# A change to a kernel

A Trainium2 kernel in raw Bass. Each change is traced through the code before it is run; then its result is given, and at the end why.

## The inputs

From the reference program:

~~~python
D_MODEL = 1024
BATCH = 1
SEQ = 512
DEPTH = 1
SB_HEADS = 8
SB_HEAD_DIM = 64
SB_WIDTH = SB_HEADS * SB_HEAD_DIM
SB_BLOCK = 128
GLA_HEADS = 4
GLA_DK = 64
GLA_DV = 128
GLA_KW = GLA_HEADS * GLA_DK
GLA_VW = GLA_HEADS * GLA_DV
GLA_RANK = 16
GLA_TAU = 16.0
GLA_CHUNK = 64
D_FF = 2816
CONV_WIDTH = 3
EPS = 1e-6
IN_SIZES = (SB_WIDTH, SB_WIDTH, SB_WIDTH,
            GLA_KW, GLA_KW, GLA_VW, GLA_VW,
            GLA_RANK,
            D_MODEL, D_MODEL)
IN_TOTAL = sum(IN_SIZES)
DEPTH_2 = 2
N_MIXERS = 2
N_A_LAYERS = (DEPTH_2 + 1) // 2
N_B_LAYERS = DEPTH_2 // 2
CHUNK = 128
GATE_WIDTH = D_MODEL
GATE_GROUPS = 8
GATE_GROUP_DIM = GATE_WIDTH // GATE_GROUPS
WINDOW_DILATIONS = ((128, 1), (512, 4), (2048, 16))
N_DIL_GROUPS = len(WINDOW_DILATIONS)
ATT_HEADS = 8
HEAD_DIM = 64
ATT_WIDTH = ATT_HEADS * HEAD_DIM
N_BUCKETS = 32
MAX_EXACT = N_BUCKETS // 2
REL_MAX_DISTANCE = max(w for w, _ in WINDOW_DILATIONS)
D_FF_2 = 4 * D_MODEL
NEG_INF = -1e30
def setup_inputs(seed=0):
    out = dict(first_inputs(seed))
    for name, value in second_inputs(seed + 1).items():
        if name != "x":
            out[name + "_2"] = value
    return out
def setup_inputs(seed=0):
    import zlib
    import numpy as np
    out = dict(_drawn_inputs(seed))
    spreads = {}
    factors = {'b_gate': 8.0,
     'b_alpha': 2.968,
     'gla_norm_g': 6.777,
     'norm_ffn_g': 3.176,
     'conv_b': 8.0,
     'a_ln_g_2': 2.889,
     'a_ln_b_2': 7.053}
    for name, (base, spread) in spreads.items():
        noise = np.random.default_rng([zlib.crc32(name.encode()), seed]).standard_normal(out[name].shape)
        drawn = base * np.exp(spread * noise) if base else spread * noise
        out[name] = __import__('jax').numpy.asarray(drawn.astype(out[name].dtype))
    for name, factor in factors.items():
        out[name] = (out[name] * factor).astype(out[name].dtype)
    return out
~~~

## The kernel

This version passes the check below. Parts that the changes do not touch are left out, as marked.

~~~python
import math
from contextlib import ExitStack
import numpy as np
import concourse.bass as bass
from concourse import mybir
F32 = mybir.dt.float32
F32R = mybir.dt.float32r
ALU = mybir.AluOpType
ACT = mybir.ActivationFunctionType
AX = mybir.AxisListType.X
P = 128
T = 512
# ... lines 13 to 37 left out
GLA_UNITS = [e for e in GLA_PLAN if e[0] in ("q", "k", "va", "vb", "gate")]
N_GLA, N_SB = len(GLA_UNITS), 24
SB_R, SB_G, SB_Q, SB_V, SB_PAIR = 3, 4, 6, 8, 6
STREAM = [("ga", 1), ("gla", N_GLA), ("sb", N_SB), ("branch", 8), ("wout", 8), ("ffin", 2 * KF), ("ffout", 3 * KD),
          ("cgv", 8), ("cgu", 8), ("cgout", 8),
          ("up00", 16), ("down00", 16), ("up01", 16), ("down01", 16),
          ("dil", 36), ("dilout", 4),
          ("up10", 16), ("down10", 16), ("up11", 16), ("down11", 16)]
U0 = {}
NU = 0
for _name, _n in STREAM:
    U0[_name] = NU
    NU += _n
A0 = {}
NA = 0
for _name, _n in [("ga", 1), ("gla", N_GLA), ("sb", N_SB), ("branch", 16), ("wout", 8), ("ffin", 2 * KF), ("ffout", 8),
                  ("cgu", 8), ("cgout", 8), ("up00", 16), ("down00", 8), ("up01", 16), ("down01", 8),
                  ("dil", 36), ("dilout", 12), ("up10", 16), ("down10", 8), ("up11", 16), ("down11", 8)]:
    A0[_name] = NA
    NA += _n
X_SPLITS = ["wout", "ffout", "cgout", "down01", "dilout"]
SQUARES = ["start", "wout", "ffout", "cgout", "down01", "dilout", "down11"]
NORMS = [n for n in SQUARES if n != "ffout"]
X0 = {n: KD * (i + 1) for i, n in enumerate(X_SPLITS)}
S0 = {n: KD * (i + (i > SQUARES.index("ffout"))) for i, n in enumerate(SQUARES)}
N0 = {n: i for i, n in enumerate(NORMS)}
R0 = {}
_n = 0
for _name, _c in [("ogla", 4), ("osb", 4), ("y", 8), ("ffin", KF), ("v", 4), ("ug", 8), ("up00", 16), ("up01", 16),
                  ("dilo", 4), ("up10", 16), ("up11", 16)]:
    R0[_name] = _n
    _n += _c
G_MIX, G_FFN, G_FIN, G_MIX2, G_MLP2, G_FIN2, G_BG = 0, 1, 2, 3, 5, 7, 8
C_CONV = 80
C_BA = C_CONV + 4 * KF
C_GG = C_BA + 2
C_LNG = C_GG + 4
C_LNB = C_LNG + KD
NP = C_LNB + KD
G_X1 = -(-NP // KD)
G_C1 = G_X1 + 1
START_BANKS = {1: 2, 2: 3}
WARM = 3
START_WEIGHTS = {0: 0, 1: 1}
BRANCH_BANKS = (0, 5, 6, 1)
CG_BANKS = (2, 3, 4, 5), (0, 1, 2, 3)
CGU_BANKS = (6, 7)
SPATIAL_BEHIND = {3: (0,), 4: (1, 2), 5: (3, 4), 6: (5, 6), 7: (7,)}
CO = {0: 0, 1: 512, 3: 896, 2: 1024}
ZO = {3: 0, 2: 512, 0: 896, 1: 1024}
CW = 1280
LOGIT = 512
DEN, NMAX, ROW = 2 * DH, 2 * DH + 2, 2 * DH + 4
TICKS = 4
STEPS = 32
DIL_UNITS = 36
LOGITS_AT, TURN_AT, SUMS_AT = {}, {}, {}
V_TURN_AT, V_SPLIT_AT = {}, {}
RESCALE_AT, WEIGHTS_AT = {}, {}
for _p in range(4):
    _d, _l = TICKS * (9 * _p + 6) - 1, TICKS * (9 * _p + 9)
    for _s in range(4):
        _n = 8 * _p + _s
        LOGITS_AT[_d + 3 * _s], TURN_AT[_d + 3 * _s + 2], SUMS_AT[_d + 3 * _s + 5] = _n, _n, _n
        _n += 4
        if _p < 3:
            LOGITS_AT[_l + 5 * _s + 1], TURN_AT[_l + 5 * _s + 3], SUMS_AT[_l + 5 * _s + 5] = _n, _n, _n
        else:
            LOGITS_AT[_l + (-2, -1, 1, 2)[_s]], TURN_AT[_l + (0, 1, 3, 4)[_s]], SUMS_AT[_l + 2 + _s] = _n, _n, _n
    for _o in range(3):
        _k = TICKS * (9 * _p + 3 * (_o + 1))
        V_TURN_AT[_k + (1 if _k < TICKS * DIL_UNITS else 0)] = 3 * _p + _o
        V_SPLIT_AT[_k + (2 if _k < TICKS * DIL_UNITS else 0)] = 3 * _p + _o
    RESCALE_AT[_l + (18 if _p < 3 else 4)] = _p
    WEIGHTS_AT[_l + (19 if _p < 3 else 5)] = _p
OUT_TURN_AT = {64: 0, 100: 1, 137: 2}
OUT_SPLIT_AT = {65: 0, 101: 1, 138: 2}
PART_AT = {TICKS * DIL_UNITS + _m: _m for _m in range(8)}
OUT_HI_AT = {148: 0, 150: 1, 151: 2}
OUT_LO_AT = {149: 0, 150: 1}
PART_BANKS = {4: 7, 5: 3, 6: 4, 7: 5}
LAST_PARTS = (0, 1, 4, 5, 2, 6, 3, 7)
UP_BANKS = {0: 2, 1: 6, 4: 3, 5: 4}
UP_FIRST, UP_PAIR = 8, 3
THIRD_BANK = 3
DIL_BANK = 4
OUT_BANKS = (2, 3)
LAST_TICK = TICKS * DIL_UNITS + KD + 1
HEAD_ROWS = slice(0, 64), slice(64, 128)
def step_of(n):
    return n // 8, n // 4 % 2, n % 4
def at(base, i=None, step=0):
    return base if i is None else i * step + base
class Chain:
    def __init__(self, eng, sem):
        self.eng, self.sem, self.n, self.i, self.step = eng, sem, 0, None, 0
    def __call__(self, ins):
        self.n += 1
        ins.then_inc(self.sem, 1)
        self.eng.wait_ge(self.sem, at(self.n, self.i, self.step))
    def loop(self, i, step, start=0):
        self.n -= start * step
        self.i, self.step, self.first = i, step, self.n
    def end(self, turns):
        assert self.n == self.first + self.step, (self.n - self.first, self.step)
        self.n = self.first + self.step * turns
        self.i = None
def build(nc, wst, xT, prm, cst, wup, wsT, bs, rb, onehot, fdram, out):
    es = ExitStack()
    with es:
        def sb(name, shape, dt=F32, st=es):
            return st.enter_context(nc.sbuf_tensor(name, shape, dt))
        def sem(name):
            return es.enter_context(nc.semaphore(name))
        raw = sb("raw", [P, 2, UT * P])
        whi = sb("whi", [P, SLOTS, UT * P], F32R)
        wlo = sb("wlo", [P, SLOTS, UT * P], F32R)
        h = sb("h", [P, KD, T])
        xhi = sb("xhi", [P, KD, T], F32R)
        xlo = sb("xlo", [P, KD, T], F32R)
        par = sb("par", [P, 224])
        con = sb("con", [P, 2, P])
        ident, ones = con[:, 0, :], con[:, 1, :]
        onesr = sb("onesr", [P, P], F32R)
        rbc = sb("rbc", [P, T])
        with ExitStack() as m1:
            osr = sb("osr", [P, 4, T], F32R, m1)
        with ExitStack() as m1:
            ssr = sb("ssr", [P, 2, T], F32R, m1)
        sq = sb("sq", [P, 2, T])
        rtmp = sb("rtmp", [P, T])
        ssum = sb("ssum", [P, T])
        few = sb("few", [P, 32])
        eps, eps2, rtok, rtk = few[:, 0:1], few[:, 1:2], few[:, 4:8], few[:, 8:16]
        PS = es.enter_context(nc.psum_tensor("ps", [P, 8 * T], F32))
        def bank(b, n=1):
            return PS[:, b * T:(b + n) * T]
        with ExitStack() as m1:
            o_gla = sb("o_gla", [P, 4, T], F32, m1)
            with ExitStack() as m:
                sq8 = sb("sq8", [P, KD, T], F32, m)
            gate_a = sb("gate_a", [P, KD, T], F32, m1)
            with ExitStack() as m:
                ga = sb("ga", [16, T], F32, m)
                wu = sb("wu", [16, 2 * P], F32, m)
                smask = sb("smask", [P, T], F32, m)
                gf = sb("gf", [P, 4, T], F32, m)
                gst = sb("gst", [P, 8, P], F32, m)
                gatt = sb("gatt", [P, 2, T], F32, m)
                gt = sb("gt", [P, 8, T], F32, m)
# ... lines 188 to 211 left out
            gs = sb("gs", [P, T], F32, m)
            ssum2 = sb("ssum2", [P, T], F32, m)
        with ExitStack() as m:
            wsr = sb("wsr", [P, 2, KD, P], F32R, m)
            wsf = sb("wsf", [P, KD, P], F32, m)
            bsb = sb("bsb", [P, KD, P], F32, m)
            rtm = sb("rtm", [P, 2, T], F32, m)
            vt = sb("vt", [P, NT, D], F32, m)
            vr = sb("vr", [P, 2, NT, D], F32R, m)
            ugh = sb("ugh", [P, KD, T], F32R, m)
            with ExitStack() as m2:
                uf = sb("uf", [P, KD, T], F32, m2)
            ugl = sb("ugl", [P, KD, T], F32R, m)
            st6 = sb("st6", [P, NT, 2, 6], F32, m)
            mv = sb("mv", [P, NT, 4], F32, m)
        with ExitStack() as m:
            mh = sb("mh", [P, 2, 16, T], F32R, m)
            mr = sb("mr", [P, 2, T], F32, m)
            ms = sb("ms", [P, 2, T], F32, m)
        with ExitStack() as m:
            oA = sb("oA", [P, NT, 4, ROW], F32, m)
            oB = sb("oB", [P, NT, 4, ROW], F32, m)
            oP = sb("oP", [P, NT, 4, ROW], F32, m)
            dqk = sb("dqk", [P, 3, 4, T], F32R, m)
            dvt = sb("dvt", [P, 3, 2, T], F32R, m)
            mtmp = sb("mtmp", [P, 2, T], F32, m)
            dvf = sb("dvf", [P, T], F32, m)
            dl = sb("dl", [P, 2, 2, 256], F32, m)
            cAB = sb("cAB", [P, 4, NT, 4, 2], F32, m)
            sb("behind_mlp", [P, 36 * T - 3 * NT * 4 * ROW - 23 * T - NT * 32], F32, m)
            with ExitStack() as m2:
                bias_a = sb("bias_a", [P, 4, LOGIT], F32, m2)
            orm = sb("orm", [P, 2, 2, T], F32R, m)
            bias_b = sb("bias_b", [P, 4, LOGIT], F32, m)
            dp = sb("dp", [P, 2, 2, 256], F32, m)
            dpt = sb("dpt", [P, 2, 2, 512], F32R, m)
            fsb = dp[0:8, :, :, :].rearrange("p a b c -> p (a b c)")
            with ExitStack() as m2:
                ohs = sb("ohs", [33, 24 + 4 * 256], F32, m2)
            oro = sb("oro", [P, 2, T], F32R, m)
            orr = [oro, orm[:, 0, :, :], orm[:, 1, :, :], dqk[:, 1, 0:2, :]]
        def gate(f):
            return gate_a[:, f, :] if f < KD else gate_b[:, f - KD, :]
        def ogla_pair(k):
            if k < 2:
                return sqk[:, 2 * k, :], sqk[:, 2 * k + 1, :]
            return osr[:, 2 * (k - 2), :], osr[:, 2 * (k - 2) + 1, :]
        def stick(x):
            return stk[:, x, :]
        def keep(x):
            return stk[:, 3 + x, :]
        def stick_and_keep(x, c):
            return stk[:, x:x + 4:3, c]
        def weights_pair(x):
            return (sw[:, 2, :], sw[:, 5, :]) if x == 0 else (sw[:, 3, :], sw[:, 4, :])
        def turned_bank(p, x):
            return bank(5, 3) if x and p < 3 else bank(2, 3)
        def products_bank(p):
            return bank(2 if p < 3 else 7)
        def bias_of(p):
            return (bias_a if p < 2 else bias_b)[:, 2 * (p % 2):2 * (p % 2) + 2, :]
        def part_bank(m):
            return bank(PART_BANKS.get(m, (A0["dilout"] + m) % 2))
        def up_bank(m):
            return bank(UP_BANKS.get(m, (A0["up10"] + m) % 2))
        def half_cols(half):
            return slice(half * T // 2, (half + 1) * T // 2)
        def half_bank(half):
            return bank((A0["down11"] + KD - 1 + half) % 2)[:, 0:T // 2]
        def half_tiles(half):
            return range(half * NT // 2, (half + 1) * NT // 2)
        def out_pair(j):
# ... lines 284 to 289 stand in the diff
        def step_out(n):
            p, part, t = step_of(n)
            o = oA[:, t, p, 0:DEN] if part else oB[:, 3 - t, p, 0:DEN]
            return o.rearrange("p (x d) -> p x d", x=2)
        def first_col(n):
            return P if step_of(n)[1:] == (1, 0) else 0
        def weigh(eng, p, parts):
            return [eng.tensor_tensor(o, o, cAB[:, k, :, p, :].unsqueeze(3).to_broadcast([P, NT, 2, DH]), ALU.mult)
                    for k, o in ((k, tile[:, :, p, 0:DEN].rearrange("p t (x d) -> p t x d", d=DH)) for k, tile in parts)]
        def hl(tile, k):
            return tile[:, 0, k, :], tile[:, 1, k, :]
        s_raw = [sem("raw0_loaded"), sem("raw1_loaded")]
        s_hi = sem("unit_hi_done")
        s_split = sem("unit_split_done")
        s_unit = sem("unit_multiplied")
        s_par = sem("params_loaded")
        s_h0 = [sem(f"h{m}_loaded") for m in range(KD)]
        s_pin = sem("decay_inputs_loaded")
        s_con = sem("constants_made")
        s_wz = sem("warm_up_zeroed")
        s_cst = sem("constants_loaded")
        s_free = sem("acc_bank_free")
        s_xhi = sem("x_hi_done")
        s_x = sem("x_split_done")
        s_sqd = sem("square_done")
        s_ss = sem("square_summed")
        s_ssp = sem("square_sums_split")
        s_nmm = sem("mean_square_multiplied")
        s_nsq = sem("rms_done")
        s_rb = sem("inverse_rms_done")
        s_rbb = sem("inverse_rms_spread")
        s_r = sem("operand_split_done")
        s_dch = sem("vector_chain")
        s_ach = sem("scalar_chain")
        s_pch = sem("pool_chain")
        s_gat = sem("gla_scores_copied")
        s_gdm = sem("decay_multiplied")
        s_gdc = sem("decay_vector_done")
        s_gad = sem("decay_scalar_done")
        s_gdn = sem("gla_outputs_normed")
        s_yad = sem("branches_added")
        s_lnd = sem("v_normalized")
        s_svz = sem("sb_values_zeroed")
        s_srs = sem("sb_restarts_made")
        s_gpe = sem("gla_multiplied")
        s_gdv = sem("gla_vector_done")
        s_gac = sem("gla_scalar_done")
        s_gpo = sem("gla_masked")
        s_sqk = sem("sb_qk_split")
        s_spe = sem("sb_multiplied")
        s_svs = sem("sb_values_split")
        s_sbk = sem("sb_stick_and_keep_done")
        s_sgs = sem("sb_gate_sigmoid_done")
        s_spo = sem("sb_masked")
        s_swt = sem("sb_weights_done")
        s_swh = sem("sb_weights_hi_done")
        s_swl = sem("sb_weights_split")
        s_sob = sem("sb_output_copied")
        s_sig = sem("gate_sigmoid_done")
        s_cv = sem("conv_done")
        s_ge = sem("gelu_done")
        s_gns = sem("gain_products_done")
        s_gnc = sem("gain_roots_done")
        s_cts = sem("token_sums_multiplied")
        s_ctr = sem("token_rms_done")
        s_ctk = sem("token_inverse_rms_done")
        s_csp = sem("token_inverse_rms_spread")
        s_h2 = sem("first_block_normed")
        s_cac = sem("v_gelu_done")
        s_agg = sem("v_statistics_done")
        s_lns = sem("v_deviation_done")
        s_vhi = sem("v_hi_done")
# ... lines 362 to 378 left out
        s_dlo = sem("dilated_logits_multiplied")
# ... lines 380 to 389 left out
        s_dad = sem("dilated_bias_added")
# ... lines 391 to 406 left out
        def mm3_heads(pe, heads, first, done=()):
            for i, (a, b) in enumerate(((0, 0), (1, 0), (0, 1))):
                for x, (o, w, v) in enumerate(heads):
                    ins = pe.matmul(o, w[a], v[b], start=first and i == 0, stop=i == 2, skip_group_check=True)
# ... lines 411 to 435 left out
        def _(pe):
# ... lines 437 to 477 left out
            def loop(name, turns, nu, groups, xs, made, count, before=None, done=0, early=0, own=None):
# ... lines 479 to 482 left out
                elif early:
# ... lines 484 to 538 left out
            def states(p):
                pe.wait_ge(s_gdv, 1 + 8 * p + 3)
                for x in range(2):
                    for n in range(7):
                        r = slice(64 * (n % 2), 64 * (n % 2) + 64)
                        c = slice((n // 2) * P, (n // 2 + 1) * P)
                        ins = mm3(pe, sbank(x, n),
                                  (gtok[r, 0, c], gtok[r, 1, c]), (gtok[r, 2 + 2 * x, c], gtok[r, 3 + 2 * x, c]),
                                  n < 2, True, skip_group_check=True)
                    ins.then_inc(s_gpe, 1)
            def outputs(p, q):
                if q < 2:
                    pe.wait_ge(s_gdv, 1 + 8 * p + 5 + q)
                    for t in range(NT):
                        c = slice(t * P, (t + 1) * P)
                        mm3(pe, bank(5 + q)[:, c], (gtok[:, 2 + 2 * q, c], gtok[:, 3 + 2 * q, c]),
                            (gatr[:, 2 * q, c], gatr[:, 2 * q + 1, c]), t == 0, True, skip_group_check=True)
                for n in {2: range(1, 5), 3: range(5, 8)}.get(q, ()):
# ... lines 557 to 564 left out
            for what, p in GLA_PLAN:
                if (what, p) in GLA_UNITS:
# ... lines 567 to 573 left out
                    elif n:
                        dense(U0["gla"] + n, A0["gla"] + n, full(1), x_tile, tick=tick)
                elif what == "decay":
                    decay(p)
                elif what == "turn":
                    turn(p)
                elif what == "states":
                    states(p)
                elif what == "norms":
# ... lines 583 to 595 left out
            for p in range(4):
# ... lines 597 to 614 left out
                def products(p=p):
                    pe.wait_ge(s_swl, 2 * p + 2)
                    for x in range(2):
                        w_hi, w_lo = weights_pair(x)
                        for c in range(NT):
                            cols = slice(CO[c], CO[c] + T - P * c)
                            ins = mm3(pe, products_bank(p)[:, c * P:], (svp[:, 0, x, c, :], svp[:, 1, x, c, :]), (w_hi[:, cols], w_lo[:, cols]),
                                      x == 0 and c == 0, True, skip_group_check=True)
# ... lines 623 to 663 left out
            def token_sums():
                pe.wait_ge(s_ss, S0["ffout"] + 2 * KD)
                for n, src in enumerate((ssum2, ssum)):
                    for t in range(NT):
                        ins = pe.matmul(bank(7)[:, NT * n + t:NT * n + t + 1], src[:, t * P:(t + 1) * P], ones[:, 0:1],
                                        start=n == 0 and t == 0, stop=True, skip_group_check=True)
                ins.then_inc(s_cts, 1)
            def spread():
                pe.wait_ge(s_ctk, 1)
                for n in range(2):
                    for t in range(NT):
                        ins = pe.matmul(bank(7 - n)[:, t * P:(t + 1) * P], rtk[:, NT * n + t:NT * n + t + 1].to_broadcast([P, P]), ident,
                                        start=t == 0, stop=True, skip_group_check=True)
                ins.then_inc(s_csp, 1)
            def positions_mixed(g):
# ... lines 679 to 684 left out
                for t in range(NT):
                    ins = mm3(pe, bank(2 + g % 4)[:, t * P:(t + 1) * P], (vr[:, 0, t, g * P:(g + 1) * P], vr[:, 1, t, g * P:(g + 1) * P]),
                              (wsr[:, 0, g, :], wsr[:, 1, g, :]), t == 0, True, skip_group_check=True)
# ... lines 688 to 709 left out
                        spread()
            pe.wait_ge(s_wsr, 1)
            pe.wait_ge(s_cac, 4)
            for n in range(2):
                ins = over_partitions(bank(4 + n), wsr[:, 0, 4 * n:4 * n + 4, :], wsr[:, 1, 4 * n:4 * n + 4, :])
            ins.then_inc(s_wsm, 1)
            pe.wait_ge(s_h2, KD)
            for m in range(KD):
                dense(U0["cgu"] + m, A0["cgu"] + m, full(1), x_tile, banks=CGU_BANKS)
                for g in SPATIAL_BEHIND.get(m, ()):
                    positions_mixed(g)
            loop("cgout", 2, 4, full(4), lambda k: (ugh[:, k, :], ugl[:, k, :]), s_r, R0["ug"], early=6)
            def bias_rows():
                pe.wait_ge(s_dld, 32)
                pe.wait_ge(s_bdv, 1)
                for g in range(4):
                    grp = max(0, g - 1)
                    ins = pe.matmul(bank(2 + g // 2)[0:8, (g % 2) * 256:(g % 2) * 256 + 256], ohs[:, 8 * grp:8 * grp + 8],
                                    ohs[:, 24 + g * 256:24 + (g + 1) * 256], start=g % 2 == 0, stop=True, skip_group_check=True)
                ins.then_inc(s_bmm, 1)
            def mlp(layer, before):
                m_t = lambda k: hl(mh, k)
                for half in range(2):
                    loop(f"up{layer}{half}", 4, 4, full(4), x_tile, s_x, X0[before], None if half else before,
                         0 if half or layer == 0 else UP_FIRST)
                    if layer == 0 and half == 0:
                        bias_rows()
                    groups = [[(2 * m + k // UT, k % UT, k) for k in range(16)] for m in range(4)]
                    if layer and half:
                        last_down(groups, m_t)
                    else:
                        loop(f"down{layer}{half}", 2, 8, groups, m_t, s_r, R0[f"up{layer}{half}"])
            def last_sums(half):
                tiles = half_tiles(half)
                for part, (made, count, src) in enumerate(((s_ss, S0["down11"] + KD - 1, ssum),
                                                           (s_sqd, S0["down11"] + KD + half, sq[:, (KD - 1) % 2, :]))):
                    pe.wait_ge(made, count)
                    for t in tiles:
                        ins = pe.matmul(bank(7)[:, t:t + 1], src[:, t * P:(t + 1) * P], ones[:, 0:1], start=part == 0 and t == tiles[0],
                                        stop=part == 1, skip_group_check=True)
                ins.then_inc(s_nmm, 1)
            def last_spread(half):
                tiles = half_tiles(half)
                pe.wait_ge(s_rb, N0["down11"] + 1 + half)
                for t in tiles:
                    ins = pe.matmul(bank(6)[:, t * P:(t + 1) * P], rtok[:, t:t + 1].to_broadcast([P, P]), ident, start=t == tiles[0],
                                    stop=True, skip_group_check=True)
                ins.then_inc(s_rbb, 1)
            def last_down(groups, xs):
                u, a = U0["down11"], A0["down11"]
                dense(u, a, groups[:1], fresh(xs, s_r, R0["up11"]))
                dense(u, a + 1, groups[1:], xs)
                dense(u + 8, a + 4, groups[:3], xs)
                acc_wait(a + KD - 1)
                for half in range(2):
                    if half:
                        pe.wait_ge(s_free, a + KD - 1)
                    for k in range(2 * UT):
                        n = u + 14 + k // UT
                        if half == 0 and k % UT == 0:
                            unit_ready(n)
                        ins = mm3(pe, half_bank(half), w_tile(n % SLOTS, k % UT), [x[:, half_cols(half)] for x in xs(k)],
                                  k == 0, k == 2 * UT - 1)
                        if half and k == 4:
                            last_sums(0)
                        if half and k == 9:
                            last_spread(0)
                    ins.then_inc(s_half, 1)
                last_sums(1)
                last_spread(1)
            mlp(0, "cgout")
            def logits(n):
# ... lines 782 to 788 stand in the diff
                    c = slice(T - (t + 1) * P, T - t * P)
                    k0 = (t - 1) * P if t else 0
                    blocks = [(2, c, slice(k0, (t + 1) * P), slice(0 if t else P, 2 * P))]
                else:
                    blocks = [(o, slice((3 - t) * P, (4 - t) * P), slice(t, T, 4), slice(o * P, (o + 1) * P)) for o in range(2)]
# ... lines 794 to 801 stand in the diff
                if n >= 2:
                    pe.wait_ge(s_dsp, n - 1)
                for x in range(2):
                    for j in range(first_col(n) // P, 2):
                        c = slice(j * P, (j + 1) * P)
                        ins = pe.transpose(step_bank(n)[:, x, c], dp[:, n % 2, x, c], ident)
                ins.then_inc(s_dtr, 1)
            def sums(n):
                p, part, t = step_of(n)
                pe.wait_ge(s_dsp, n + 1)
                if n % 4 == 0:
                    pe.wait_ge(s_dvs, 3 * p + (3 if part else 2))
                if n:
                    pe.wait_ge(s_dof, n)
                start = True
                for x in range(2):
                    for j in range(first_col(n) // P, 2):
                        o, kt = (2, t - 1 + j) if part else (j, t)
                        v = slice(kt * P + 64 * x, kt * P + 64 * x + 64)
                        c = slice(x * 256 + j * P, x * 256 + (j + 1) * P)
                        both = bank(6)[:, x * P:(x + 1) * P].rearrange("p (h d) -> p h d", h=2)
                        pe.matmul(both, dpt[:, n % 2, 0, c], dvt[:, o, :, v], start=start, stop=False, skip_group_check=True)
                        ins = pe.matmul(both[:, 0, :], dpt[:, n % 2, 1, c], dvt[:, o, 0, v], start=False, stop=True,
                                        skip_group_check=True)
                        start = False
                ins.then_inc(s_dpv, 1)
            def v_turned(v):
                pe.wait_ge(s_free, A0["dil"] + 3 * (v + 1))
                if v:
                    pe.wait_ge(s_dvs, v)
                if v in (5, 8, 11):
                    pe.wait_ge(s_r, R0["dilo"] + v // 3)
                for t in range(NT):
                    src = dvf[:, t * P:(t + 1) * P] if v % 3 == 2 else dvf[:, t::4]
                    ins = pe.transpose(bank(7)[:, t * P:(t + 1) * P], src, ident)
                ins.then_inc(s_dtv, 1)
            def out_part(m):
                if m == 0:
                    pe.wait_ge(s_r, R0["dilo"] + 3)
                if m < 4:
                    acc_wait(A0["dilout"] + m)
                if m == 4:
                    pe.wait_ge(s_dvs, 12)
                if m == 5:
                    pe.wait_ge(s_dad, STEPS)
                if m == 6:
                    pe.wait_ge(s_dsp, STEPS)
                for k in range(3):
                    u, f = U0["dilout"] + (3 * m + k) // UT, (3 * m + k) % UT
                    if k == 0 or f == 0:
                        unit_ready(u)
                    ins = mm3(pe, part_bank(m), w_tile(u % SLOTS, f), out_pair(k), k == 0, k == 2 and m < 4)
                    if f == UT - 1:
                        ins.then_inc(s_unit, 1)
                if m < 4:
                    ins.then_inc(s_dop, 1)
            def outputs_turned(j, b):
                for t in range(NT):
                    ins = pe.transpose(bank(b)[:, t * P:(t + 1) * P], oA[:, t, j, 0:DEN], ident)
                ins.then_inc(s_otr, 1)
            def attend(tick):
                if tick in SUMS_AT:
# ... lines 864 to 871 stand in the diff
                if tick in PART_AT:
                    out_part(PART_AT[tick])
                if tick in V_TURN_AT:
                    v_turned(V_TURN_AT[tick])
                if tick in OUT_TURN_AT:
                    j = OUT_TURN_AT[tick]
                    pe.wait_ge(s_pmr, j + 1)
                    pe.wait_ge(s_dvs, 3 * j + 5)
                    outputs_turned(j, 7)
            for k in range(36):
                xs = x_tile if k else fresh(x_tile, s_x, X0["down01"])
                own = dict(banks=(DIL_BANK,) * 2, free=True) if k == 2 else {}
                dense(U0["dil"] + k, A0["dil"] + k, full(1), xs, tick=lambda q: attend(TICKS * k + q), **own)
                if k == 0:
                    norm("down01")
            for tick in range(TICKS * 36, LAST_TICK):
                attend(tick)
            pe.wait_ge(s_r, R0["up10"])
            u = U0["dilout"] + 3
            unit_ready(u)
            for m in LAST_PARTS:
                if m < 4:
                    acc_wait(A0["dilout"] + 4 + m)
                ins = mm3(pe, part_bank(m), w_tile(u % SLOTS, m), out_pair(3), m < 4, True)
                ins.then_inc(s_dop if m != LAST_PARTS[-1] else s_unit, 1)
            def first_up_units():
                u, a = U0["up10"], A0["up10"]
                def tile(j, k):
                    ins = mm3(pe, up_bank(j), w_tile((u + j) % SLOTS, k), x_tile(k), k == 0, k == KD - 1)
                    if k == KD - 1:
                        ins.then_inc(s_unit, 1)
                unit_ready(u + 1)
                for k in range(KD):
                    pe.wait_ge(s_x, X0["dilout"] + k + 1)
                    for j in range(2 if k < UP_PAIR else 3):
                        tile(j, k)
                    if k == UP_PAIR - 1:
                        unit_ready(u + 2)
                        pe.wait_ge(s_free, A0["dilout"] + 8)
                        for kk in range(UP_PAIR):
                            tile(2, kk)
                norm("dilout")
                for j in range(3, UP_FIRST):
                    unit_ready(u + j)
                    if j >= 6:
                        pe.wait_ge(s_free, a + j - 3)
                    for k in range(KD):
                        tile(j, k)
            first_up_units()
            mlp(1, "dilout")
        @block.scalar
        def _(act):
            chain = Chain(act, s_ach)
            def hi(u, i=None, s=0):
                n = u + LOOK
                if n >= NU:
                    return
                act.wait_ge(s_raw[n % 2], at(16 * (n // 2 + 1), i, 8 * s))
                if n >= SLOTS:
                    act.wait_ge(s_unit, at(n - SLOTS + 1, i, s))
                act.activation(whi[:, n % SLOTS, :], raw[:, n % 2, :], ACT.Copy).then_inc(s_hi, 1)
            def x_hi(m, xn, g, sn, i=None, s=0, mi=None):
                hm = h[:, m, :]
                if sn >= 2:
                    act.wait_ge(s_ss, at(sn - 1, i, s))
                if g is not None:
                    act.activation(xhi[:, m, :], hm, ACT.Copy, scale=par[:, 8 * g + m:8 * g + m + 1] if mi is None else
                                   par[:, bass.ds(mi + 8 * g, 1)]).then_inc(s_xhi, 1)
                elif i is not None:
                    act.wait_ge(s_h0[0], 16)
                act.activation(sq[:, sn % 2, :], hm, ACT.Square).then_inc(s_sqd, 1)
            def rms(name):
# ... lines 944 to 970 left out
            for what, p in GLA_PLAN:
                if (what, p) in GLA_UNITS:
                    hi(U0["gla"] + GLA_UNITS.index((what, p)))
                elif what == "decay":
# ... lines 975 to 981 left out
                elif what == "cumulate":
# ... lines 983 to 988 left out
                elif what == "norms":
# ... lines 990 to 1092 left out
            def mlp(layer, g):
                for half in range(2):
# ... lines 1095 to 1117 left out
                    elif layer == 0:
# ... lines 1119 to 1146 left out
            def attend(tick):
# ... lines 1148 to 1161 left out
                if tick in LOGITS_AT:
                    n = LOGITS_AT[tick]
# ... lines 1164 to 1191 left out
        def _(dve):
# ... lines 1193 to 1273 left out
            for what, p in DVE_GLA_PLAN:
                E = 11 * p
                if (what, p) in GLA_UNITS:
# ... lines 1277 to 1279 left out
                    rows(U0["gla"] + n, A0["gla"] + n, dst, b=START_BANKS.get(n))
                elif what == "cumulate":
# ... lines 1282 to 1293 left out
                elif what == "scale":
# ... lines 1295 to 1301 left out
                elif what == "turn":
# ... lines 1303 to 1308 left out
                elif what == "states":
# ... lines 1310 to 1323 left out
                elif what == "normed":
# ... lines 1325 to 1539 left out
            for m in range(2, KD):
# ... lines 1541 to 1543 left out
                for g in SPATIAL_BEHIND.get(m, ()):
# ... lines 1545 to 1548 left out
            def mlp(layer, g):
                for half in range(2):
# ... lines 1551 to 1586 left out
                    elif layer == 0:
# ... lines 1588 to 1593 left out
                            hm = h[:, m, :]
                            dve.tensor_tensor(hm, hm, bank((A0[dn] + m) % 2), ALU.add).then_inc(s_free, 1)
                if layer == 0:
                    sums_split("down01")
                    inverse_rms("down01")
            def residual_x(dn, g, name):
                residual(dn, 2, 8, 4, g)
            dve.memset(ohs[32:33, 0:24], NEG).then_inc(s_bdv, 1)
            mlp(0, G_MIX2 + 1)
            def out_of_bank(k):
                p, o, j = k // 9, k // 3 % 3, k % 3
                u, a = U0["dil"] + k, A0["dil"] + k
                if j == 2:
                    rows(u, a, dvf[:, :], b=DIL_BANK if k == 2 else None)
                    return
                dve.wait_ge(s_unit, u + 1)
                dst = mtmp[:, j, :]
                back, acc, r = dst if j else dst[:, ::-1], bank(a % 2), rbc[:, :]
                if j == 0 and o < 2:
                    back = dst.rearrange("p (r q) -> p q r", r=4)[:, ::-1, ::-1]
                    acc, r = (v.rearrange("p (q r) -> p q r", r=4) for v in (acc, r))
                dve.scalar_tensor_tensor(back, acc, DH ** -0.5 if j == 0 else 1.0, r, ALU.mult,
                                         ALU.mult).then_inc(s_free, 1)
                dve.wait_ge(s_free, a + 1)
                if p and j == 0:
                    dve.wait_ge(s_dlo, 8 * p - (4 if o < 2 else 0))
                split(dqk[:, o, 2 * j, :], dqk[:, o, 2 * j + 1, :], dst, s_dqk)
            def rescale(p):
                dve.wait_ge(s_perm, 64 * (p + 1))
                dve.wait_ge(s_dlg, 8 * p + 8)
                nA, nB = oA[:, :, p, NMAX:ROW], oP[:, :, p, NMAX:ROW]
                chain(dve.tensor_tensor(cAB[:, 0, :, p, :], nA, nB, ALU.min))
                chain(dve.tensor_tensor(cAB[:, 1, :, p, :], cAB[:, 0, :, p, :], nA, ALU.subtract))
                dve.tensor_tensor(cAB[:, 2, :, p, :], cAB[:, 0, :, p, :], nB, ALU.subtract).then_inc(s_min, 1)
            def weights(p):
                c1, c2, c3 = (cAB[:, k, :, p, :] for k in (1, 2, 3))
                dA, dB = oA[:, :, p, DEN:NMAX], oP[:, :, p, DEN:NMAX]
                dve.wait_ge(s_mex, p + 1)
                dve.wait_ge(s_dac, 8 * p + 8)
                chain(dve.tensor_tensor(dA, dA, c1, ALU.mult))
                chain(dve.tensor_tensor(dB, dB, c2, ALU.mult))
                chain(dve.tensor_tensor(dA, dA, dB, ALU.add))
                chain(dve.reciprocal(c3, dA))
                chain(dve.tensor_tensor(c1, c1, c3, ALU.mult))
                dve.tensor_tensor(c2, c2, c3, ALU.mult).then_inc(s_fac, 1)
                if p == 3:
                    dve.wait_ge(s_fac, 4)
                    dve.wait_ge(s_dof, STEPS)
                    chain(weigh(dve, 3, [(1, oA), (2, oP)])[1])
                    dve.tensor_tensor(oA[:, :, 3, 0:DEN], oA[:, :, 3, 0:DEN], oP[:, :, 3, 0:DEN], ALU.add).then_inc(s_mrg, 1)
            def add_part(m, part):
                if part == 0:
                    dve.wait_ge(s_dop, m + 1)
                elif m != LAST_PARTS[-1]:
                    dve.wait_ge(s_dop, 4 + LAST_PARTS.index(m) + 1)
                else:
                    dve.wait_ge(s_unit, U0["dilout"] + 4)
                if part and m == 0:
                    dve.wait_ge(s_free, A0["dilout"] + 4)
                dve.tensor_tensor(h[:, m, :], h[:, m, :], part_bank(m), ALU.add).then_inc(s_free, 1)
            def outputs_split(j, b):
                dve.wait_ge(s_otr, j + 1)
                b3 = bank(b).rearrange("p (t q) -> p t q", q=P)[:, :, ::-1]
                o_hi, o_lo = (o.rearrange("p (t q) -> p t q", q=P) for o in out_pair(j))
                split(o_hi, o_lo, b3, s_r)
            def probs_lo(n):
                c0 = first_col(n)
                hi3, lo3 = (dpt[:, n % 2, part, :].rearrange("p (x c) -> p x c", x=2) for part in range(2))
                dve.wait_ge(s_dhi, n + 1)
                dve.tensor_tensor(lo3[:, :, c0:], step_bank(n)[:, :, c0:], hi3[:, :, c0:].bitcast(F32),
                                  ALU.subtract).then_inc(s_dsp, 1)
            def logits_masked(n):
                p, part, t = step_of(n)
# ... lines 1667 to 1673 stand in the diff
                dve.tensor_tensor(dl[:, n % 2, :, c0:], z[:, :, c0:256], bias_of(p)[:, :, b0 + c0:b0 + 256],
                                  ALU.add).then_inc(s_dad, 1)
                dve.wait_ge(s_dad, n + 1)
                dve.tensor_reduce(o[:, tt, p, NMAX:ROW], dl[:, n % 2, :, c0:], AX, ALU.max, negate=True).then_inc(s_dlg, 1)
            def attend(tick):
                if tick in OUT_LO_AT:
                    lo(U0["dilout"] + OUT_LO_AT[tick])
                if PART_AT.get(tick - 1, 4) < 4:
                    add_part(PART_AT[tick - 1], 0)
                if tick in SUMS_AT:
                    n = SUMS_AT[tick]
                    dve.wait_ge(s_dco, n + 1)
                    dve.tensor_tensor(step_out(n), sum_halves()[1], step_out(n), ALU.add).then_inc(s_dof, 1)
                if tick in LOGITS_AT:
                    logits_masked(LOGITS_AT[tick])
                if tick in TURN_AT:
                    probs_lo(TURN_AT[tick])
                if tick in V_SPLIT_AT:
                    v = V_SPLIT_AT[tick]
                    dve.wait_ge(s_dtv, v + 1)
                    if v >= 3:
                        dve.wait_ge(s_dpv, 8 * (v // 3) - (4 if v % 3 < 2 else 0))
                    split(dvt[:, v % 3, 0, :], dvt[:, v % 3, 1, :], bank(7), s_dvs)
                if tick in OUT_SPLIT_AT:
                    outputs_split(OUT_SPLIT_AT[tick], 7)
                if tick in RESCALE_AT:
                    rescale(RESCALE_AT[tick])
                if tick in WEIGHTS_AT:
                    weights(WEIGHTS_AT[tick])
            dve.wait_ge(s_bld, 128)
            for tick in range(LAST_TICK):
                k, q = tick // TICKS, tick % TICKS
                late = q == 0 and tick in LOGITS_AT
                if q == 0 and 0 < k <= 36 and not late:
                    out_of_bank(k - 1)
                if q == 1 and k < 36:
                    lo(U0["dil"] + k)
                attend(tick)
                if late and k <= 36:
                    out_of_bank(k - 1)
                if tick == 150:
                    outputs_split(3, 2)
            lo(U0["dilout"] + 2)
            add_part(0, 1)
            for m in range(KD):
                if m < KD - 1:
                    add_part(m + 1, 1)
                x_lo(m, X0["dilout"] + m, G_MLP2 + 1)
                if m == 2:
                    lo(U0["dilout"] + 3)
            lo(U0["up10"])
            sums_split("dilout")
            lo(U0["up10"] + 1)
            inverse_rms("dilout")
            mlp(1, None)
            def last_add(half):
                hm = h[:, KD - 1, half_cols(half)]
                dve.wait_ge(s_half, half + 1)
                dve.tensor_tensor(hm, hm, half_bank(half), ALU.add).then_inc(s_free, 1)
            def last_inverse(half):
                t = half_tiles(half)
                dve.wait_ge(s_nsq, N0["down11"] + 1 + half)
                dve.reciprocal(rtok[:, t[0]:t[-1] + 1], rtok[:, t[0]:t[-1] + 1]).then_inc(s_rb, 1)
            def last_normed(half, tiles):
                c = half_cols(half)
                dve.wait_ge(s_rbb, half + 1)
                for m in tiles:
                    dve.scalar_tensor_tensor(h[:, m, c], h[:, m, c], par[:, 8 * G_FIN2 + m:8 * G_FIN2 + m + 1], bank(6)[:, c],
                                             ALU.mult, ALU.mult).then_inc(s_fin, 1)
            last_add(0)
            last_inverse(0)
            last_normed(0, range(6))
            last_add(1)
# ... lines 1747 to 1888 left out
def kernel(**inputs):
    import concourse.bacc as bacc
    from concourse.bass_utils import run_bass_kernel_spmd
    a = {k: np.asarray(v) for k, v in inputs.items()}
# ... lines 1893 to 1903 left out
    arrays = {k: np.ascontiguousarray(v) for k, v in arrays.items()}
    nc = bacc.Bacc("TRN2", target_bir_lowering=False, num_devices=1)
    args = [nc.dram_tensor(n, v.shape, mybir.dt.from_np(v.dtype), kind="ExternalInput").ap() for n, v in arrays.items()]
# ... lines 1907 to 1912 left out
~~~

## The check

Each version is built for the chip and then run in the instruction-level simulator with its race detector on. The run must end, and the outputs must be finite and agree with the reference within bounds. A version can fail by a data race, a semaphore race, a deadlock, NaN or inf, wrong values, a read of memory that it has not written, or a refusal by the build. The simulator fills memory that was never written with NaN and refuses most reads of bytes that still belong to an earlier tile.

## Change 1, to the kernel above

~~~diff
--- before.py
+++ after.py
@@ -284,6 +284,8 @@
             return orr[j][:, 0, :], orr[j][:, 1, :]
         def step_bank(n):
             return bank(4 + n % 2).rearrange("p (x c) -> p x c", x=2)
+        def logit_half(n):
+            return bank(2, 2).rearrange("p (x h c) -> p x h c", x=2, h=2)[:, :, n % 2, :]
         def sum_halves():
             both = bank(6)[:, 0:2 * P].rearrange("p (x h d) -> p x h d", x=2, h=2)
             return both[:, :, 0, :], both[:, :, 1, :]
@@ -782,7 +784,7 @@
                 p, part, t = step_of(n)
                 if n % 4 == 0:
                     pe.wait_ge(s_dqk, 6 * p + (6 if part else 4))
-                if n:
+                if n and n % 2 == 0:
                     pe.wait_ge(s_dad, n)
                 rows = [slice(0, 64), slice(64, 128)]
                 if part:
@@ -794,8 +796,8 @@
                 for i, (o, q, k, c) in enumerate(blocks):
                     for a, b in ((0, 2), (1, 2), (0, 3)):
                         for x, r in enumerate(rows):
-                            ins = pe.matmul(bank(2 + x)[:, c], dqk[r, o, a, q], dqk[r, o, b, k], start=i == 0 and (a, b) == (0, 2),
-                                            stop=b == 3, skip_group_check=True)
+                            ins = pe.matmul(logit_half(n)[:, x, c], dqk[r, o, a, q], dqk[r, o, b, k],
+                                            start=n % 2 == 0 and i == 0 and (a, b) == (0, 2), stop=b == 3, skip_group_check=True)
                 ins.then_inc(s_dlo, 1)
             def turned(n):
                 pe.wait_ge(s_dac, n + 1)
@@ -864,8 +866,9 @@
                     sums(SUMS_AT[tick])
                 if tick in TURN_AT:
                     turned(TURN_AT[tick])
-                if tick in LOGITS_AT:
-                    logits(LOGITS_AT[tick])
+                if tick in LOGITS_AT and LOGITS_AT[tick] % 2 == 0:
+                    for n in range(2):
+                        logits(LOGITS_AT[tick] + n)
                 if tick == TICKS * DIL_UNITS + 7:
                     pe.wait_ge(s_mrg, 1)
                     outputs_turned(3, 2)
@@ -1667,7 +1670,7 @@
                 o, tt = (oA, t) if part else (oB, 3 - t)
                 c0 = first_col(n)
                 b0 = 0 if part else 256
-                z = bank(2, 2).rearrange("p (x c) -> p x c", x=2)
+                z = logit_half(n)
                 dve.wait_ge(s_dlo, n + 1)
                 if n >= 2:
                     dve.wait_ge(s_dac, n - 1)
~~~

### Trace

1. Hunks in order.
   - New `logit_half(n)`: a view of banks 2 and 3 as x (bank), h (256-column half) and c, with half `n % 2` picked.
   - `logits`: `wait_ge(s_dad, n)` now stands only for even n above 0.
   - `logits` matmuls: the output moves from `bank(2 + x)[:, c]` to `logit_half(n)[:, x, c]`, and `start` needs n even.
   - PE `attend`: at the tick of an even n both `logits(n)` and `logits(n+1)` are issued, and odd ticks issue none.
   - `logits_masked`: `z` becomes `logit_half(n)`.

2. Shape and address. `bank(2, 2)` has 1024 columns, so x=2, h=2 gives c=256. For n=0 the view is columns 0-255 of bank 2 and of bank 3; for n=1 it is 256-511 of each. `c` in the matmuls is `slice(o * P, (o + 1) * P)` or `slice(0 if t else P, 2 * P)`, so at most 256. Each matmul output stays inside one 2 KiB bank. `z[:, :, c0:256]` has shape [P, 2, 256-c0], which matches `dl[:, n % 2, :, c0:]`. It is one PSUM input plus `bias_of(p)`, which is SBUF, so the operands are legal.

3. Does the accumulation survive with no `start` on odd n? Take n=0. For each x the first (0,2) matmul of i=0 carries start; the Trainium skill's PSUM page says that this clears the bits of the whole bank in the quadrants written. The stationary slices are 128 columns, so all four quadrants clear. Block i=0 writes columns 0-127 and block 1 writes 128-255, each overwriting on its first pass and adding on the next two. n=1 then finds the bits of columns 256-511 clear, so its first pass overwrites and later ones add. In part 1 n=4 has t=0 and writes only columns 128-255 of half 0, and its start still clears the bank; n=5 writes all 256 columns of half 1. The last pair is 30 and 31, with start on 30. Values are sound.

4. Does an even start destroy live data in the odd half? Before `logits(2)` stands `pe.wait_ge(s_dad, 2)`. That count is reached when the `tensor_tensor` of `logits_masked(1)`, the reader of half 1, has finished. Half 0 was read by masked(0), count 1. So both halves are free. The same holds at n=16 with count 16 and at n=30 with count 30. The write-after-read hazard on identical bytes is closed.

5. Operands of the early odd step. n=0 waits `s_dqk` 4, and n=1 uses the same o=0,1 data. n=4 waits 6, and n=5 uses o=2. The pair never straddles a multiple of 4, so the odd step inherits the wait of its group. On the overwrite side, `split(dqk...)` waits on `s_dlo` of `8 * p - (4 if o < 2 else 0)`, a count of finished steps, unchanged in meaning.

6. Can it hang? For p=0 the ticks are 23, 26, 29, 32 for n=0-3 and 37, 42, 47, 52 for n=4-7. PE now issues 0 and 1 at 23, 2 and 3 at 29, 4 and 5 at 37. The even wait is at its former place; the odd one adds no wait. At tick 29 PE wants `s_dad` 2, incremented by DVE at its tick 26, whose wait `s_dlo` 2 was met by the tick-23 work. Its `s_dac` wait of n-1 exists only for n of 2 or more; the ACT lines that feed it are partly left out, but no increment there was moved. For p=3 the ticks are 142, 143, 145, 146, so 30 and 31 go at 145. `out_part(5)` at 149 on bank 3 waits `s_dad` 32, and `outputs_turned(3, 2)` at 151 follows `s_mrg`. No cycle appears.

7. Semaphore race? `s_dlo` is still raised once per step by PE in order n, and `s_dad` by DVE alone. Each threshold has one meeting increment. Closed.

8. What orders PE's write of n+1 against DVE's read of n? At tick 23, `logits(0)` ends with `ins.then_inc(s_dlo, 1)`, making `s_dlo` 1. PE proceeds at once to `logits(1)`: `if n and n % 2 == 0` skips the wait, and `n % 4` is 1, so there is no `s_dqk` wait either. Its twelve matmuls (two blocks, three passes, two heads) write columns 256-511 of banks 2 and 3, all 128 partitions. Meanwhile DVE, released by `dve.wait_ge(s_dlo, n + 1)` at 1, runs the bias add reading columns 0-255 of the same two banks, all 128 partitions. Nothing makes DVE wait for `s_dlo` 2 before masked(0), and nothing makes PE wait for `s_dad` 1 before logits(1).

9. Is disjoint columns enough? No: the PSUM page states that a TensorE write and a VectorE read in one bank and quadrant at once raise a collision, disjoint columns included, with no arbitration and wrong data for the reader. A different address does not help; only another bank or quadrant does. Before the change `if n: pe.wait_ge(s_dad, n)` kept PE off banks 2 and 3 until the add of n-1 was done; the change removes exactly that for odd n. Splitting by h within each bank leaves both steps in both banks. Elsewhere on printed lines, `step_bank` alternates whole banks and `half_bank` uses another bank per half.

10. Could a later chain order them in practice? On a middle trip, n=16 and 17: PE waits `s_dad` 16, writes half 0, signals 17, then writes half 1 with no wait. DVE's masked(16) needs `s_dlo` 17, and its other wait is `s_dac` 15, an older step. The pair is unordered again, and so it is for 30 and 31. DVE may by chance be late, but no wait guarantees it.

11. Weighing. The values, the bits, the same-byte reuse and the progress all hold. The one fault is the unordered PE write and DVE read in banks 2 and 3, present in all sixteen pairs and first at n=0/1. The forecast is a PSUM bank conflict reported as a data race; the residual doubt is whether the conflict is flagged for disjoint columns.

Verdict before the run: it fails with a data race (chance of passing: 20 in 100).

### Result

The version failed with a data race.

~~~text
PsumBankConflict: PSUM bank conflict (core 0): DVE READ(ps) and the earlier PE WRITE(ps) both use PSUM bank 2, partitions 0-31, and nothing orders them: the earlier instruction is PE instruction #5951 and engine DVE is only synchronized with PE instructions through #5940.
Prior Instruction I-5434 :  PE Matmult out=[dt.float32@ps_set+1408:[[4096, 128], [1, 128]]] in=[dt.float32r@dqk_set+3585:[[6144, 64], [4, 128]], dt.float32r@dqk_set+2304:[[6144, 64], [1, 128]]] start_tensor_calc=False stop_tensor_calc=True tile_size=(64, 128) tile_position=(0, 0) 
Current Instruction I-12688 : DVE TensorTensor wait:S[dilated_logits_multiplied]>=1 out=[dt.float32@dl_set:[[1024, 128], [1, 512]]] in=[dt.float32@ps_set+1024:[[4096, 128], [512, 2], [1, 256]], dt.float32@bias_a_set+256:[[2048, 128], [512, 2], [1, 256]]] op=AluOpType.add  update:S[dilated_bias_added]++1
~~~

## Trying a fix

Step 8 found it: PE #5951 is the last head-0 matmul of `logits(1)`, writing bank 2 from ps+1408, while `logits_masked(0)` waits only for count 1, hence PE through #5940. The even bias add must wait for both steps of the pair.

~~~diff
--- before.py
+++ after.py
@@ -1672,5 +1672,5 @@
                 b0 = 0 if part else 256
                 z = logit_half(n)
-                dve.wait_ge(s_dlo, n + 1)
+                dve.wait_ge(s_dlo, n + 2 - n % 2)
                 if n >= 2:
                     dve.wait_ge(s_dac, n - 1)
~~~

For even n the wait becomes n + 2, for odd n it stays n + 1, so both reads follow both writes; the next pair still waits for `s_dad` of both. No cycle is visible: `logits(n+1)` is issued in the same PE tick and waits for nothing that DVE does after the even add. Heads keep separate banks. The residual risk is a left-out line or a fault that the first one hid. Chance of passing: 88 in 100.

The patched version passed the check.

The run confirms that an even bias add waiting for `s_dlo` n + 2 passes; the patched version was not run on a chip. The patch cures the fault: PE's writes for both steps now precede either read, while pairing and packed halves stay. It gives up the overlap of the even add with the odd step's matmuls, which sharing a bank forbids. The even add's longer wait is one way and not the only one: a wait of `logits(n + 1)` for `s_dad` n + 1, which the kernel had before the change, would also order the two accesses; that variant was not run. No other printed place needs the same mend.

## Why change 1 failed

The rule comes from the Trainium skill's PSUM page: PE and DVE may not access one bank and quadrant together, even at disjoint columns. Before the change, `if n: pe.wait_ge(s_dad, n)` held PE back until the previous add was done.

A chip would be exposed too: the page measures that such overlapping accesses raise an error and that the colliding reader mostly gets wrong data; not run here.

The trace in hindsight. The cause was reached: step 8 found the missing order and step 9 supplied the bank rule. Recounted: twelve matmuls per part-0 step, ticks 23, 26, 29, 32 and 142, 143, 145, 146, `s_dlo` 17 and `s_dac` 15 at n=16, sixteen pairs; these agree with the code. Step 6's progress claim rested partly on left-out scalar lines, as it said; the patched version ran to its end. The failing result settles step 11's doubt: the conflict is flagged although the columns are disjoint. No second fault showed.

To carry over. When two steps are packed into halves of one PSUM bank and a wait between their producer and consumer goes, check that the read of the first half and the writes to the second half are still ordered, in either direction, wherever two engines share a quadrant, since the hazard is per bank and quadrant, not per column.
